# A change to a kernel

A Trainium2 kernel in raw Bass. Each change is traced through the code before it is run; then its result is given, and at the end why.

## The inputs

From the reference program:

~~~python
D_MODEL = 1024
BATCH = 1
SEQ = 256
DEPTH = 2
CTX_LEN = 256
GRID_W = 64
ROPE_BASE = 10000.0
EPS = 1e-6
DA_HEADS = 4
DA_DIM = 64
DA_VDIM = 2 * DA_DIM
Q_BLOCK = 128
SW_HEADS = 8
SW_KV_HEADS = 2
SW_GROUP = SW_HEADS // SW_KV_HEADS
SW_DIM = 64
WINDOW = 128
RT_HEADS = 4
RT_KDIM = 64
RT_VDIM = 128
RT_CHUNK = 128
BRANCH_W = 512
N_BRANCH = 3
SPLIT_SIZES = (
    DA_HEADS * 2 * DA_DIM, DA_HEADS * 2 * DA_DIM, DA_HEADS * DA_VDIM,
    SW_HEADS * SW_DIM, SW_KV_HEADS * SW_DIM, SW_KV_HEADS * SW_DIM,
    RT_HEADS * RT_KDIM, RT_HEADS * RT_KDIM, RT_HEADS * RT_VDIM,
    RT_HEADS * RT_VDIM,
    N_BRANCH * D_MODEL,
)
D_IN = sum(SPLIT_SIZES)
N_EXPERTS = 16
N_GROUPS = 4
EXPERTS_PER_GROUP = N_EXPERTS // N_GROUPS
TOP_K = 2
D_EXPERT = 512
kernel_name = "hybrid_diffusion_trunk_diffattn_swa_retnet_groupmoe"
_drawn_inputs = setup_inputs
def setup_inputs(seed: int = 0) -> dict:
    key = jax.random.key(seed)
    ks = jax.random.split(key, 24)
    nrm = lambda k, shape, s: jax.random.normal(k, shape, jnp.float32) * s
    L, D, E, F = DEPTH, D_MODEL, N_EXPERTS, D_EXPERT
    gamma_logit = jnp.log(2.0 ** (5.0 + jnp.arange(RT_HEADS, dtype=jnp.float32)) - 1.0)
    return {
        "x": nrm(ks[0], (BATCH, SEQ, D), 1.0),
        "c": nrm(ks[1], (BATCH, D), 1.0),
        "ctx": nrm(ks[2], (BATCH, CTX_LEN, D), 1.0),
        "c_ctx": nrm(ks[3], (D,), 1.0),
        "w_ada": nrm(ks[4], (L, D, 6 * D), 0.5 * D ** -0.5),
        "b_ada": nrm(ks[5], (L, 6 * D), 0.01),
        "norm_mix_g": 1.0 + nrm(ks[6], (L, D), 0.05),
        "norm_ffn_g": 1.0 + nrm(ks[7], (L, D), 0.05),
        "w_in": nrm(ks[8], (L, D, D_IN), D ** -0.5),
        "diff_lambda": nrm(ks[9], (L, 4, DA_DIM), 0.1),
        "diff_subln_g": 1.0 + nrm(ks[10], (L, DA_VDIM), 0.05),
        "swa_sink": nrm(ks[11], (L, SW_HEADS), 0.5),
        "ret_decay": gamma_logit + nrm(ks[12], (L, 2, RT_HEADS), 0.1),
        "ret_gn_g": 1.0 + nrm(ks[13], (L, RT_HEADS * RT_VDIM), 0.05),
        "w_branch": nrm(ks[14], (L, N_BRANCH, BRANCH_W, D), BRANCH_W ** -0.5),
        "w_out": nrm(ks[15], (L, D, D), D ** -0.5),
        "router_w": nrm(ks[16], (D, E), D ** -0.5),
        "router_b": nrm(ks[17], (E,), 0.01),
        "w_exp_gate": nrm(ks[18], (L, E, D, F), D ** -0.5),
        "w_exp_up": nrm(ks[19], (L, E, D, F), D ** -0.5),
        "w_exp_down": nrm(ks[20], (L, E, F, D), F ** -0.5),
        "final_g": 1.0 + nrm(ks[21], (D,), 0.05),
    }
def setup_inputs(seed=0):
    import zlib
    import numpy as np
    out = dict(_drawn_inputs(seed))
    spreads = {}
    factors = {'swa_sink': 8.0}
    for name, (base, spread) in spreads.items():
        noise = np.random.default_rng([zlib.crc32(name.encode()), seed]).standard_normal(out[name].shape)
        drawn = base * np.exp(spread * noise) if base else spread * noise
        out[name] = jnp.asarray(drawn.astype(out[name].dtype))
    for name, factor in factors.items():
        out[name] = (out[name] * factor).astype(out[name].dtype)
    return out
~~~

## The kernel

This version passes the check below. Parts that the changes do not touch are left out, as marked.

~~~python
import math
from contextlib import ExitStack
import numpy as np
import concourse.bass as bass
from concourse import mybir
ALU = mybir.AluOpType
ACT = mybir.ActivationFunctionType
AX = mybir.AxisListType
F32 = mybir.dt.float32
BF16 = mybir.dt.bfloat16
I32 = mybir.dt.int32
P = 128
D = 1024
KD = D // P
SEQ = 256
CTX = 256
TOK = CTX + SEQ
NT = TOK // P
XT = CTX // P
DEPTH = 2
GRID_W = 64
EPS = 1e-6
HD = 64
SCALE = HD ** -0.5
DA_H, SW_H, SW_KV, RT_H = 4, 8, 2, 4
WINDOW = P
BW = 512
KB = BW // P
# ... lines 29 to 32 left out
COLS = 256
# ... lines 34 to 38 left out
MODS = 6 * KD
# ... lines 40 to 46 stand in the diff
TAB = 384
def shape_constants():
# ... lines 49 to 51 left out
    rows, cols = (t // GRID_W).astype(np.float32), (t % GRID_W).astype(np.float32)
# ... lines 53 to 75 left out
    return c, r.reshape(P, 8 * TAB)
# ... lines 77 to 83 stand in the diff
    at = 0
# ... lines 85 to 90 left out
        last[s] = key
# ... lines 92 to 95 left out
        ada = iter(range(DIRECT if l == 0 else 0, ADA_TILES))
# ... lines 97 to 101 left out
        ada = iter(range(ADA_TILES))
# ... lines 103 to 117 left out
        at = 2 * first
# ... lines 119 to 123 left out
        self.engine, self.sem, self.n = engine, sem, 0
# ... lines 125 to 128 left out
class Moe:
    def __init__(self, sem, name):
# ... lines 131 to 135 left out
        self.silu = sem(name + "_silu_ready")
# ... lines 137 to 143 left out
        self.rows = sem(name + "_rows_in")
        self.y = sem(name + "_y_out")
def trunk(nc, x, c, ctx, c_ctx, w_ada, b_ada, norm_mix_g, norm_ffn_g, w_in, diff_lambda, diff_subln_g,
          swa_sink, ret_decay, ret_gn_g, w_branch, w_out, router_w, router_b, w_exp_gate, w_exp_up,
# ... lines 148 to 154 stand in the diff
    gate_v = w_exp_gate.rearrange("l e (k p) c -> l e p k c", p=P)
    up_v = w_exp_up.rearrange("l e (k p) c -> l e p k c", p=P)
    down_v = w_exp_down.rearrange("l e (k p) c -> l e p k c", p=P)
# ... lines 158 to 164 stand in the diff
        def sb(name, cols, dt=F32):
            return stack.enter_context(nc.sbuf_tensor(name, [P, cols], dt))
        def sem(name):
            return stack.enter_context(nc.semaphore(name))
        res = sb("residual", NT * D)[:, :].rearrange("p (t d) -> p t d", t=NT)
        hT = sb("hT", KD * TOK)[:, :].rearrange("p (k t) -> p k t", k=KD)
# ... lines 171 to 181 stand in the diff
        lgwork = sb("lgwork", 4 * DEPTH * 2 * RT_H)[:, :].rearrange("p (a n) -> p a n", a=4)
        rw = sb("rw", KD * EXPERTS)[:, :].rearrange("p (k e) -> p k e", e=EXPERTS)
# ... lines 184 to 198 left out
        tri_ones = sb("tri_ones", 2 * P, BF16)
# ... lines 200 to 208 left out
        arena = sb("arena", ARENA)
        def region(at, n):
            assert at + n <= ARENA
            return arena[:, at:at + n]
        def chunks(at, k, n=TOK):
            return region(at, k * n).rearrange("p (k t) -> p k t", k=k)
# ... lines 215 to 223 left out
        oT = [aqT, bqT, chunks(11776, KB)]
        yT = chunks(2048, KD)
# ... lines 226 to 241 stand in the diff
        ffn_row = chunks(18944, 4, D)
# ... lines 243 to 246 left out
        mix_tmp = region(16896, D)
# ... lines 248 to 275 stand in the diff
        xn_turned, h_act, h_dve = sem("xn_turned"), sem("h_kept_act"), sem("h_kept_dve")
# ... lines 277 to 281 left out
        o_ready, o_kept = sem("o_ready"), sem("o_kept")
# ... lines 283 to 293 left out
        picked = [sem(f"results_of_tile{i}_in") for i in range(NT)]
        x_done, f_ready, out_done = sem("x_done"), sem("final_ready"), sem("out_done")
        y_scaled = sem("y_scaled")
        moe = Moe(sem, "moe")
# ... lines 298 to 304 stand in the diff
        rows_of = [1 if first_tile(l) else 2 for l in range(DEPTH)]
        def before(counts, l):
            return sum(counts[:l])
        def projections(l):
            lo = first_tile(l) * P
# ... lines 310 to 329 left out
            rows(CG, cg, BW, first_tile(l), "silu")
            return out
        jobs = [projections(l) for l in range(DEPTH)]
        n_act = [sum(j[6] != "dve" for j in js) for js in jobs]
        n_dve = [sum(j[6] == "dve" for j in js) for js in jobs]
        n_rope = [sum(j[6] in ("rope", "bk") for j in js) for js in jobs]
# ... lines 336 to 352 left out
        n_units = [len(u) for u in units]
# ... lines 354 to 361 left out
        def slot(n):
            s = slots[n][0]
            return ring[:, s * TILE:(s + 1) * TILE]
        def kview(n):
            return slot(n).rearrange("p (k c) -> p k c", k=KD)
        def wide(n):
            return slot(n)[:, 0:KB * COLS].rearrange("p (k c) -> p k c", k=KB)
        def expert_slot(s, k):
# ... lines 370 to 385 stand in the diff
                return (gate_ready if kind == "gate" else br_ready,
# ... lines 387 to 396 left out
        def _(sp):
# ... lines 398 to 404 stand in the diff
                    return in_v[l, :, :, GATES + COLS * j:GATES + COLS * (j + 1)]
                if kind == "branch":
                    return branch_v[l, j // 4, j % 4]
                return out_v[l, j]
            def load(n):
# ... lines 410 to 434 stand in the diff
                    mod_row(l, cnd, 4, ffn_row[:, cnd, :], ffn_in)
# ... lines 436 to 440 left out
                def first_expert(j):
                    for half in range(2):
                        sp.wait_ge(*multiplied(in_slot_before(l, 2 * ws[j] + half)))
# ... lines 444 to 489 left out
            sp.dma_start(fg_row, final_g.partition_broadcast(P)).then_inc(fg_in, 16)
            for t in range(XT, NT):
                sp.wait_ge(f_ready, t - XT + 1)
                sp.dma_start(out[0, P * (t - XT):P * (t - XT + 1), :], h_tok[:, t, :]).then_inc(out_done, 16)
            sp.wait_ge(out_done, 16 * (NT - XT))
        @block.tensor
        def _(pe):
            def product(dst, pairs):
                last = None
                for i, (a, b) in enumerate(pairs):
# ... lines 500 to 530 stand in the diff
            for l in range(DEPTH):
                t0 = first_tile(l)
                lo = t0 * P
                for u in range(NORM):
# ... lines 535 to 540 stand in the diff
                    for i in range(2):
                        last = pe.transpose(ps[:, u % 4, P * i:P * (i + 1)],
                                            xn[:, 2 * cnd + i, P * k:P * (k + 1)], ident)
# ... lines 544 to 549 stand in the diff
                for i, (wt, form, at, width, dst, tok, keep) in enumerate(jobs[l]):
# ... lines 551 to 563 left out
                    def rotate(i, raw):
                        pe.wait_ge(*kept_by(l, i))
                        if rope >= 2:
                            pe.wait_ge(rope_done, rope - 1)
# ... lines 568 to 572 left out
                    pending = (i, dst) if keep in ("rope", "bk") else None
                    if i + 1 == len(jobs[l]) or jobs[l][i + 1][0] != wt:
                        if l == 0:
# ... lines 576 to 583 stand in the diff
                    g = base + i
# ... lines 585 to 628 left out
                def outputs(i):
# ... lines 630 to 655 left out
                    last.then_inc(o_ready, 1)
                pe.wait_ge(proj_act, before(n_act, l + 1))
                pe.wait_ge(proj_dve, before(n_dve, l + 1))
# ... lines 659 to 665 stand in the diff
# ... lines 666 to 671 left out
                pe.wait_ge(o_kept, base + n_units[l])
                for b_n, b in enumerate(BRANCH_ORDER):
                    if b != 1:
                        pe.wait_ge(fin_done, 2 * l + b_n)
# ... lines 676 to 683 left out
                    for m in range(KD):
# ... lines 685 to 696 left out
                        if m == 0:
                            pe.wait_ge(oT_ready, 12 * l + 4 * b_n + 4)
                        if v >= 2:
                            pe.wait_ge(y_acc, v - 1)
                        wb = wide(branch_n)
# ... lines 702 to 709 stand in the diff
# ... lines 710 to 717 left out
                def router(t):
                    pe.wait_ge(h2_act, before(nq, l) + t - t0 + 1)
# ... lines 720 to 724 left out
                for t in range(t0, NT):
# ... lines 726 to 736 left out
                    if t > t0:
# ... lines 738 to 745 stand in the diff
# ... lines 746 to 754 left out
# ... lines 755 to 762 stand in the diff
# ... lines 763 to 806 left out
                with pe.If(largest > CAP):
# ... lines 808 to 811 left out
                    with pe.Fori(0, EXPERTS) as e:
                        with pe.Fori(1, ROUNDS) as r:
# ... lines 814 to 819 left out
# ... lines 820 to 855 stand in the diff
                for t in range(of, to):
# ... lines 857 to 866 left out
            def tile_done(l, i):
                act.wait_ge(x_done, before(nq, l) + i + 1)
            for l in range(DEPTH):
# ... lines 870 to 873 left out
                for cnd in range(2):
                    squares(ready, junk, XT * cnd, XT * (cnd + 1))
# ... lines 876 to 881 stand in the diff
                    act.wait_ge(xn_turned, NORM * l + u + 1)
                    act.activation(hT[:, k, 2 * P * cnd:2 * P * (cnd + 1)], ps[:, u % 4, 0:2 * P], ACT.Identity,
# ... lines 884 to 889 stand in the diff
                def powers(h):
                    if h == 0:
                        act.wait_ge(ret_in, 16 * (l + 1))
# ... lines 893 to 899 left out
# ... lines 900 to 905 stand in the diff
                    if keep == "silu":
# ... lines 907 to 914 stand in the diff
# ... lines 915 to 919 left out
                    if i >= 2 and units[l][i - 2][0] == "c":
                        act.wait_ge(o_ready, g - 1)
                    act.wait_ge(b_max if kind == "b" else a_max, of_kind(l, i, kind))
                    for j in range(2):
                        ins = act.activation(prob[:, g % 2, 512 * j:512 * j + nk], ps[:, 2 * (g % 2) + j, 0:nk], ACT.Exp,
# ... lines 925 to 928 left out
                def keep_turned(i):
# ... lines 930 to 935 left out
                    act.activation(probT[:, 0:n], ps[:, 4, 0:n], ACT.Copy).then_inc(pt_act, 1)
# ... lines 937 to 939 left out
                for i in range(n_units[l]):
                    if i + 1 < n_units[l]:
# ... lines 942 to 947 stand in the diff
                        act.activation(r[:, t0:NT, :], a[:, t0:NT, :], ACT.Sqrt, bias=eps[:, :], scale=1.0 / P)\
                           .then_inc(fin_std, 1)
                for b_n, b in enumerate(BRANCH_ORDER):
                    for j in range(KB):
                        act.wait_ge(o_turned, 12 * l + 4 * b_n + j + 1)
                        src = ps[:, 4 + j % 2, P * t0:TOK]
                        dst = oT[b][:, j, P * t0:TOK]
                        if b == 1:
                            ins = act.activation(dst, src, ACT.Copy)
# ... lines 957 to 972 left out
                def keep_h2(t):
                    act.wait_ge(h2_turned, 2 * (before(nq, l) + t - t0) + 2)
                    act.activation(hT[:, 4:8, P * t:P * (t + 1)],
                                   ps[:, (2 * (t - t0) + 1) % 4, :].rearrange("p (k t) -> p k t", k=4),
                                   ACT.Copy).then_inc(h2_act, 1)
# ... lines 978 to 982 left out
# ... lines 983 to 990 stand in the diff
                                   ACT.Copy).then_inc(m.rowsT_act, 1)
                def expert(m, k, next_rows, y_before):
                    act.wait_ge(m.gate, k)
                    act.activation(silu_e[0:CAP, :], ps[0:CAP, 0, :], ACT.Silu).then_inc(m.silu, 1)
# ... lines 995 to 1024 left out
        def _(dve):
            step = Steps(dve, dve_step)
# ... lines 1027 to 1035 stand in the diff
                step(dve.tensor_tensor(lt, lv[:, :, 0, :], lv[:, :, 1, :], ALU.mult))
# ... lines 1037 to 1053 left out
                step(dve.scalar_tensor_tensor(out=acc, in0=acc, scalar=1.0, in1=s_, op0=ALU.add, op1=ALU.mult))
# ... lines 1055 to 1116 stand in the diff
                    dve.wait_ge(xn_turned, NORM * l + u + 1)
# ... lines 1118 to 1128 left out
                def roped(dst, is_bk, n):
# ... lines 1130 to 1134 left out
                    if is_bk:
                        dve.wait_ge(rope_done, n + 1)
                        for kv in range(SW_KV):
                            for half in range(2):
# ... lines 1139 to 1145 stand in the diff
                        out_ap = dst[:, tok] if form == "T" else dst[:, tok, 0:width]
# ... lines 1147 to 1151 left out
                    pending = (dst, keep == "bk") if keep in ("rope", "bk") else None
                    tile_ends = i + 1 == len(jobs[l]) or jobs[l][i + 1][0] != wt
# ... lines 1154 to 1165 stand in the diff
                    g = base + i
# ... lines 1167 to 1170 left out
                    if kind == "c":
                        if i >= 2:
                            dve.wait_ge(o_ready, g - 1)
# ... lines 1174 to 1279 left out
                for b_n, b in enumerate(BRANCH_ORDER):
                    for m in range(KD):
# ... lines 1282 to 1287 left out
                        else:
                            part = ytmp[:, v % 2, 0:TOK - lo]
                            dve.wait_ge(y_acc, v - 1)
                            step(dve.tensor_tensor(part, sg, br, ALU.mult))
                            dve.tensor_tensor(y, y, part, ALU.add).then_inc(y_acc, 1)
                        if b_n == 0 and m == 1:
# ... lines 1294 to 1301 stand in the diff
                                    ps[:, 2 * (t - t0) % 4, :].rearrange("p (k t) -> p k t", k=4)).then_inc(h2_dve, 1)
                dve.wait_ge(g1_in, 16 * before(rows_of, l + 1))
                for t in range(t0, NT):
                    cnd = int(t >= XT)
# ... lines 1306 to 1362 left out
                    step(dve.tensor_reduce(dest[:, 0:n, j:j + 1], flat(rt_a), AX.X, ALU.add))
# ... lines 1364 to 1373 stand in the diff
                       .then_inc(m.rowsT_dve, 1)
                def expert(m, k, next_rows, y_before):
                    dve.wait_ge(m.silu, k)
# ... lines 1377 to 1420 left out
            for t in range(XT, NT):
                dve.wait_ge(std_ready, roots(DEPTH, t - XT + 1))
                step(dve.reciprocal(rstd[:, t:t + 1], rstd[:, t:t + 1]))
                dve.scalar_tensor_tensor(out=h_tok[:, t, :], in0=res[:, t, :], scalar=rstd[:, t:t + 1],
# ... lines 1425 to 1430 stand in the diff
            pool.dma_start(list_d.rearrange("(p n) o -> p (n o)", p=P), zero_i[:, :]).then_inc(zeroed, 16)
            pool.wait_ge(ids_ready, 1)
            pool.wait_ge(zeroed, 16)
            def gather(m, k, rows):
                pool.dma_start(idx_i[0:CAP, :], rows, allow_slow_non_contiguous=True).then_inc(m.idx, 16)
                pool.wait_ge(m.idx, k * 16)
                pool.sem_inc(pool_step, 1)
                pool.indirect_dma_start(out=rows_e[0:CAP, :], out_offset=None, in_=h_d,
# ... lines 1439 to 1444 stand in the diff
                                                in_offset=bass.IndirectOffsetOnAxis(
# ... lines 1446 to 1476 left out
    shape = (P, n, width)
# ... lines 1478 to 1501 left out
~~~

## The check

Each version is built for the chip and then run in the instruction-level simulator with its race detector on. The run must end, and the outputs must be finite and agree with the reference within bounds. A version can fail by a data race, a semaphore race, a deadlock, NaN or inf, wrong values, a read of memory that it has not written, or a refusal by the build. The simulator fills memory that was never written with NaN and refuses most reads of bytes that still belong to an earlier tile.

## Change 1, to the kernel above

~~~diff
--- before.py
+++ after.py
@@ -40,7 +40,9 @@
 AQ, AK, AV, BQ, BK, BV, CQ, CK, CV, CG, GATES = (int(v) for v in np.cumsum(
     [0, 512, 512, 512, 512, 128, 128, 256, 256, 512, 512]))
 W_IN_TILES = GATES // COLS
-ADA_TILES = MODS * P // COLS
+ADA_GROUPS = 3
+ADA_TILES = ADA_GROUPS * KD
+ADA_W = MODS * P // ADA_GROUPS
 DIRECT = 8
 C_ID, C_COS, C_SIN, C_PERM, C_TRI, C_ONE, C_MUP, C_MLO, C_E, C_PRI, C_END = (int(v) for v in np.cumsum(
     [0, P, SEQ, SEQ, P, P, P, P, P, EXPERTS, EXPERTS]))
@@ -77,7 +79,7 @@
 def first_tile(l):
     return 0 if l < DEPTH - 1 else XT
 def ada_after(j):
-    return min(DIRECT + max(j + 1, 0) + min(j + 1, 2), ADA_TILES)
+    return min(DIRECT + 2 * max(j, 0), ADA_TILES)
 def weight_tiles():
     order, slots, expert_slots = [], [], []
     last, fills = [None] * RING, [0] * RING
@@ -148,7 +150,7 @@
           w_exp_down, final_g, consts, ret_consts, out):
     order, slots, expert_slots = weight_tiles()
     place = {key: n for n, key in enumerate(order)}
-    ada_v = w_ada.rearrange("l (k p) (j c) -> l j p k c", p=P, c=COLS)
+    ada_v = w_ada.rearrange("l (k p) (g c) -> l g k p c", p=P, g=ADA_GROUPS)
     in_v = w_in.rearrange("l (k p) c -> l p k c", p=P)
     branch_v = w_branch.rearrange("l b (k p) (h c) -> l b h p k c", p=P, c=COLS)
     out_v = w_out.rearrange("l (k p) (h c) -> l h p k c", p=P, c=COLS)
@@ -158,7 +160,7 @@
     list_d = nc.dram_tensor("slot_tokens", (TOK * EXPERTS, 1), I32, kind="Internal").ap()
     h_d = nc.dram_tensor("moe_rows", (TOK, D), F32, kind="Internal").ap()
     y_d = nc.dram_tensor("moe_results", (TOK * EXPERTS, D), F32, kind="Internal").ap()
-    mod_d = nc.dram_tensor("mod_rows", (DEPTH, 2 * MODS, P), F32, kind="Internal").ap()
+    mod_d = nc.dram_tensor("mod_rows", (DEPTH, 2, 2 * ADA_W), F32, kind="Internal").ap()
     list_v = list_d.rearrange("(q e) o -> e q o", e=EXPERTS)
     y_v = y_d.rearrange("(q e) d -> e q d", e=EXPERTS)
     with ExitStack() as stack:
@@ -171,11 +173,11 @@
         ring = sb("ring", RING * TILE)
         cst = sb("cst", C_END)
         ret_tab = sb("ret_tab", RT_H * 2 * TAB)[:, :].rearrange("p (h j u) -> p h j u", h=RT_H, j=2)
-        mods = sb("mods", DEPTH * 2 * MODS)[:, :].rearrange("p (l c m) -> p l c m", l=DEPTH, c=2)
-        b_col = sb("b_col", DEPTH * MODS)
-        NCOL = 2 * KD + 4 * KD + DEPTH + DEPTH * KB
+        mods = sb("mods", DEPTH * 2 * 2 * KD)[:, :].rearrange("p (l c m) -> p l c m", l=DEPTH, c=2)
+        gain = sb("gain", DEPTH * 512)[:, :].rearrange("p (l n) -> p l n", l=DEPTH)
+        NCOL = DEPTH + DEPTH * KB
         p_col = sb("p_col", NCOL)
-        condT = sb("condT", KD * 2)[:, :].rearrange("p (k c) -> p k c", c=2)
+        cond = sb("cond", KD * 32)[:, :].rearrange("p (k c) -> p k c", c=32)
         sink = sb("sink", DEPTH * SW_H)
         rbias = sb("rbias", EXPERTS)
         loggam = sb("loggam", DEPTH * 2 * RT_H)
@@ -226,16 +228,18 @@
         sig = chunks(15872, 2, TOK)
         ytmp = chunks(16896, 2)
         xn = chunks(18944, NT, D)
-        junk = region(14336, 512).bitcast(BF16)
+        junk = region(6144, 512).bitcast(BF16)
         ret_c = region(15872, 8 * TAB).rearrange("p (a u) -> p a u", a=4)
         ret_t = chunks(23040, 2, 2 * TAB)
         lam_in = region(0, DEPTH * 4 * HD)
         lam_t = region(512, DEPTH * 2 * HD)
         rows_in = chunks(1024, 2, P)
-        ada_sums = [(chunks(20480, 2, COLS), chunks(24576, 2, COLS)), (chunks(8192, 2, COLS), chunks(18432, 2, COLS))]
-        ada_early = chunks(2048, 2, COLS)
-        def ada_sum(l, j):
-            return ada_early if (l, j) in ((0, 3), (0, 7)) else ada_sums[l][j % 2]
+        bias_at = ((2048, 13824, 14336), (8192, 8704, 9216))
+        mod_at = ((24576, 14848, 15360), (9728, 10240, 10752))
+        def bias_rows(l, g, n=1):
+            return chunks(bias_at[l][g], n, 512)
+        def mod_rows(l, g, n=1):
+            return chunks(mod_at[l][g], n, 512)
         scoreT = region(3072, TOK)
         g_row = chunks(23040, 2, D)
         fg_row = region(18944, D)
@@ -248,28 +252,27 @@
         fin_tmp = region(17920, BW)
         y_tok = region(3072, 2 * NT * D).rearrange("p (t c d) -> p t c d", t=NT, c=2)
         silu_e, hid_e, hidT_e = region(14336, FE), region(14848, FE), chunks(15360, KF, P)
-        mod_sb = sb('mod_sb', P)
         ident = cst[:, C_ID:C_ID + P]
         cosT, sinT = cst[:, C_COS:C_COS + SEQ], cst[:, C_SIN:C_SIN + SEQ]
         perm, ones = cst[:, C_PERM:C_PERM + P], cst[:, C_ONE:C_ONE + P]
         below, every = tri_ones[:, 0:P], tri_ones[:, P:2 * P]
         m_up, m_lo = cst[:, C_MUP:C_MUP + P], cst[:, C_MLO:C_MLO + P]
         e_num, pri = cst[:, C_E:C_E + EXPERTS], cst[:, C_PRI:C_PRI + EXPERTS]
-        PARAMS = 12
-        PC_MIX, PC_FFN = 2 * KD, 2 * KD + DEPTH * KD
-        PC_SUB, PC_GN = 2 * KD + 2 * DEPTH * KD, 2 * KD + 2 * DEPTH * KD + DEPTH
+        PARAMS = 7
+        PC_SUB, PC_GN = 0, DEPTH
         ps = stack.enter_context(nc.psum_tensor("ps", [P, 8, 512], F32))
         param_in, x_in, const_in, ret_in = sem("param_in"), sem("x_in"), sem("const_in"), sem("ret_in")
         slot_in = [sem(f"slot{s}_in") for s in range(RING)]
         expert_in = [sem(f"expert_{name}_in") for name in ("gate", "up", "down")]
-        ada_parts = sem("ada_parts")
         ada_ready = sem("ada_ready")
+        ident_in, cond_in, bias_in = sem("ident_in"), sem("cond_in"), [sem(f"bias{n}_in") for n in range(3)]
+        rows_zeroed, mods_row = sem("rows_zeroed"), sem("mods_row_ready")
         eps_set = sem("eps_set")
         cols_turned, cols_kept = sem("cols_turned"), sem("cols_kept")
         cond_ready, lam_ready = sem("cond_ready"), sem("lam_ready")
         lam_exp, gam_ready = sem("lam_exp"), sem("gam_ready")
-        mods_a, mods_b = sem("mods_a_ready"), sem("mods_b_ready")
-        mods_turned, mods_kept, mods_out = sem("mods_turned"), sem("mods_kept"), sem("mods_out")
+        mods_a = sem("mods_a_ready")
+        mods_turned, mods_out = sem("mods_turned"), sem("mods_out")
         ret_pow, ret_done = sem("ret_pow"), sem("ret_done")
         sq_ready, std_ready, xn_ready = sem("sq_ready"), sem("std_ready"), sem("xn_ready")
         rstd_ready = sem("rstd_ready")
@@ -298,7 +301,7 @@
         more = [Moe(sem, f"more{l}") for l in range(DEPTH)]
         more_w = [[sem(f"more{l}_slot{s}_in") for s in range(3)] for l in range(DEPTH)]
         more_go = [sem(f"more{l}_go") for l in range(DEPTH)]
-        dve_step, pool_step, ada_step = sem("dve_step"), sem("pool_step"), sem("ada_step")
+        dve_step, pool_step = sem("dve_step"), sem("pool_step")
         nq = [NT - first_tile(l) for l in range(DEPTH)]
         def roots(l, n):
             return sum(2 + q for q in nq[:l]) + n
@@ -370,16 +373,12 @@
             return ring[:, 2 * s * TILE:2 * (s + 1) * TILE].rearrange("p (k c) -> p k c", k=k)
         def arrived(eng, n):
             return eng.wait_ge(slot_in[slots[n][0]], 16 * slots[n][1])
-        def direct(l, j):
-            return l == 0 and j < DIRECT and j % 2 == 0
-        def in_parts(l, j):
-            return sum(not direct(m, i) for m in range(l + 1) for i in range(ADA_TILES) if (m, i) <= (l, j))
         GB = 3 * KD
         NORM = 2 * KD
         def multiplied(key):
             kind, l, j = key
             if kind == "ada":
-                return (ada_ready, ADA_TILES * l + j + 1) if direct(l, j) else (ada_parts, in_parts(l, j))
+                return ada_ready, ADA_TILES * l + j + 1
             if kind == "in":
                 return proj_ready, before(n_jobs, l) + sum(job[0] <= j for job in jobs[l])
             if kind in ("gate", "branch"):
@@ -398,7 +397,7 @@
             def source(key):
                 kind, l, j = key
                 if kind == "ada":
-                    return ada_v[l, j]
+                    return ada_v[l, j // KD, j % KD]
                 if kind == "in":
                     return in_v[l, :, :, COLS * j:COLS * (j + 1)]
                 if kind == "gate":
@@ -410,25 +409,23 @@
                 s, _, last = slots[n]
                 if last is not None:
                     sp.wait_ge(*multiplied(last))
-                sp.dma_start(wide(n) if order[n][0] == "branch" else kview(n), source(order[n]))\
+                to = {"branch": wide, "ada": slot}.get(order[n][0], kview)
+                sp.dma_start(to(n), source(order[n]))\
                   .then_inc(slot_in[s], 16)
             def expert_tile(l, e, j, s, arrival):
                 sp.dma_start(expert_slot(s, KF if j == 2 else KD), (gate_v, up_v, down_v)[j][l, e])\
                   .then_inc(arrival, 16)
             def mod_row(l, cond, m, dst, done):
-                src = mod_d[l, cond * MODS + m * KD:cond * MODS + (m + 1) * KD, :].rearrange("k c -> (k c)")
-                sp.dma_start(dst, src.partition_broadcast(P)).then_inc(done, 16)
+                sp.dma_start(dst, mod_d[l, cond, D * (m - 2):D * (m - 1)].partition_broadcast(P)).then_inc(done, 16)
             n = 0
             for l in range(DEPTH):
                 t0 = first_tile(l)
                 conds = (0, 1) if t0 == 0 else (1,)
                 while order[n] != ("out", l, 0):
-                    if n == 2:
-                        sp.wait_ge(param_in, 16 * PARAMS)
                     load(n)
                     n += 1
                 sp.wait_ge(oT_ready, 12 * (l + 1))
-                sp.wait_ge(mods_out, 16 * (l + 1))
+                sp.wait_ge(mods_out, 32 * (l + 1))
                 for cnd in conds:
                     mod_row(l, cnd, 2, g_row[:, cnd, :], g1_in)
                 for cnd in conds:
@@ -500,31 +497,23 @@
                     last = pe.matmul(dst, a, b, start=(i == 0), stop=(i == len(pairs) - 1))
                 return last
             def ada_tile(l, j):
-                if direct(l, j):
-                    n = place[("ada", l, j)]
-                    arrived(pe, n)
-                    w = kview(n)
-                    for i in range(COLS // P):
-                        m = COLS // P * j + i
-                        last = product(ps[:, 7, 2 * m:2 * m + 2],
-                                       [(w[:, k, P * i:P * (i + 1)], condT[:, k, :]) for k in range(KD)])
-                else:
-                    pe.wait_ge(ada_parts, in_parts(l, j))
-                    for i in range(COLS // P):
-                        for cnd in range(2):
-                            at = 2 * (COLS // P * j + i) + cnd
-                            last = pe.matmul(ps[:, 7, at:at + 2], ada_sum(l, j)[:, cnd, P * i:P * (i + 1)], ones[:, 0:2],
-                                             start=True, stop=True)
+                g, k = divmod(j, KD)
+                n = place[("ada", l, j)]
+                if k == 0 and ADA_GROUPS * l + g > 0:
+                    pe.wait_ge(mods_row, ADA_GROUPS * l + g)
+                arrived(pe, n)
+                for c in range(4):
+                    last = pe.matmul(ps[32 * c:32 * (c + 1), 7, :], cond[:, k, :], slot(n)[:, 512 * c:512 * (c + 1)],
+                                     start=(k == 0), stop=(k == KD - 1))
                 last.then_inc(ada_ready, 1)
             def mods_turn(l):
-                pe.wait_ge(mods_b, l + 1)
-                pe.transpose(ps[0:2 * MODS, 6, 0:P], mods[:, l, :, :].rearrange("p c m -> p (c m)"), ident)\
-                  .then_inc(mods_turned, 1)
-            pe.wait_ge(const_in, 16)
-            pe.wait_ge(param_in, 16 * PARAMS)
-            pe.transpose(ps[:, 0, 0:DEPTH * MODS], rows_in[0:DEPTH * MODS, 0, :], ident[0:DEPTH * MODS, 0:DEPTH * MODS])\
-              .then_inc(cols_turned, 1)
-            pe.transpose(ps[:, 1, 0:NCOL], rows_in[0:NCOL, 1, :], ident[0:NCOL, 0:NCOL]).then_inc(cols_turned, 1)
+                pe.wait_ge(mods_row, ADA_GROUPS * l + 1)
+                for q in range(4):
+                    last = pe.transpose(ps[:, 6, P * q:P * (q + 1)], mod_rows(l, 0)[:, 0, P * q:P * (q + 1)], ident)
+                last.then_inc(mods_turned, 1)
+            pe.wait_ge(ident_in, 16)
+            pe.wait_ge(cond_in, 32)
+            pe.transpose(ps[:, 0, 0:2 * KD], rows_in[0:2 * KD, 0, :], ident[0:2 * KD, 0:2 * KD]).then_inc(cols_turned, 1)
             pe.wait_ge(cond_ready, 1)
             for j in range(DIRECT):
                 ada_tile(0, j)
@@ -535,6 +524,8 @@
                     cnd, k = divmod(u, KD)
                     if k == 0:
                         pe.wait_ge(xn_ready, NT * l + 2 * cnd + 2)
+                    if u == 4 and l == 0:
+                        mods_turn(0)
                     if u >= 4:
                         v = NORM * l + u - 4
                         pe.wait_ge(h_act if v % 2 else h_dve, v // 2 + 1)
@@ -544,6 +535,9 @@
                     last.then_inc(xn_turned, 1)
                 pe.wait_ge(h_act, KD * (l + 1))
                 pe.wait_ge(h_dve, KD * (l + 1))
+                if l == 0:
+                    pe.wait_ge(param_in, 16 * PARAMS)
+                    pe.transpose(ps[:, 6, 0:NCOL], rows_in[0:NCOL, 1, :], ident[0:NCOL, 0:NCOL]).then_inc(cols_turned, 1)
                 rope = before(n_rope, l)
                 pending = None
                 ada = DIRECT
@@ -576,8 +570,6 @@
                             while ada < ada_after(wt - 1):
                                 ada_tile(0, ada)
                                 ada += 1
-                if l == 0:
-                    mods_turn(0)
                 base = before(n_units, l)
                 def scores(i):
                     kind, h, t = units[l][i]
@@ -659,7 +651,8 @@
                 pe.wait_ge(rope_done, before(n_rope, l + 1))
                 pe.wait_ge(bk_done, l + 1)
                 if l == 0:
-                    pe.wait_ge(mods_kept, 1)
+                    pe.wait_ge(mods_row, ADA_GROUPS)
+                    pe.wait_ge(cols_kept, 1)
                 scores(0)
                 scores(1)
                 for i in range(n_units[l]):
@@ -702,8 +695,14 @@
                         last = product(ps[:, 2 + v % 2, lo:TOK],
                                        [(wb[:, k, P * (m % 2):P * (m % 2 + 1)], oT[b][:, k, lo:TOK]) for k in range(KB)])
                         last.then_inc(br_ready, 1)
-                        if l + 1 < DEPTH and KD * b_n + m:
-                            ada_tile(l + 1, KD * b_n + m - 1)
+                        if l + 1 < DEPTH:
+                            j = KD * b_n + m - 1
+                            if j == KD + 2:
+                                mods_turn(l + 1)
+                            if j >= 0:
+                                ada_tile(l + 1, j)
+                            if j == ADA_TILES - 2:
+                                ada_tile(l + 1, j + 1)
                 def turn_h2(t):
                     pe.wait_ge(h2_ready, before(nq, l) + t - t0 + 1)
                     for half in range(2):
@@ -738,8 +737,6 @@
                         turn_h2(t - 1)
                     if t > t0 + 1:
                         router(t - 2)
-                if l + 1 < DEPTH:
-                    ada_tile(l + 1, ADA_TILES - 1)
                 router(NT - 2)
                 turn_h2(NT - 1)
                 router(NT - 1)
@@ -755,8 +752,9 @@
                 product(ps[:, 5, 64:64 + EXPERTS], [(every, assign[:, s, :]) for s in range(nq[l])])\
                     .then_inc(placed, 1)
                 pe.wait_ge(count_ready, l + 1)
-                if l == 0:
-                    mods_turn(1)
+                if l + 1 < DEPTH:
+                    pe.wait_ge(mods_row, ADA_GROUPS * (l + 2))
+                    pe.wait_ge(mods_a, l + 2)
                 def turn_rows(m, k):
                     pe.wait_ge(m.rows, k * 16)
                     for j in range(KD):
@@ -820,36 +818,47 @@
                             pe.wait_ge(m.y_dve, k)
                             pe.nop().then_inc(more_go[l], 1)
                 pe.nop()
-        def keep_mods(act, l):
-            act.wait_ge(mods_turned, l + 1)
-            act.activation(mod_sb[0:2 * MODS, :], ps[0:2 * MODS, 6, 0:P], ACT.Copy).then_inc(mods_kept, 1)
-            act.wait_ge(mods_kept, l + 1)
-            act.dma_start(mod_d[l], mod_sb[0:2 * MODS, :]).then_inc(mods_out, 16)
+        def quarters(rows, cnd):
+            return rows[cnd:P:32]
+        def store_mods(act, l):
+            act.wait_ge(mods_row, ADA_GROUPS * (l + 1))
+            for cnd in range(2):
+                act.dma_start(mod_d[l, cnd, :].rearrange("(g c n) -> c g n", g=2, c=4),
+                              quarters(mod_rows(l, 1, 2), cnd)).then_inc(mods_out, 16)
+        def load_bias(act, l, g, n, done):
+            for cnd in range(2):
+                act.dma_start(quarters(bias_rows(l, g, n), cnd),
+                              b_ada[l, ADA_W * g:ADA_W * (g + n)].rearrange("(g c n) -> c g n", g=n, c=4)).then_inc(done, 16)
         @block.scalar
         def _(act):
-            act.dma_start(cst[:, :], consts).then_inc(const_in, 16)
-            act.dma_start(rows_in[0:DEPTH * MODS, 0, :], b_ada.rearrange("l (m c) -> (l m) c", c=P)).then_inc(param_in, 16)
-            at = 0
-            for src in (c.rearrange("b (k c) -> (b k) c", c=P), c_ctx.rearrange("(k c) -> k c", c=P),
-                        norm_mix_g.rearrange("l (k c) -> (l k) c", c=P), norm_ffn_g.rearrange("l (k c) -> (l k) c", c=P),
-                        diff_subln_g, ret_gn_g.rearrange("l (k c) -> (l k) c", c=P)):
-                act.dma_start(rows_in[at:at + src.shape[0], 1, :], src).then_inc(param_in, 16)
-                at += src.shape[0]
-            for dst, src in ((sink[:, :], swa_sink.rearrange("l h -> (l h)")), (rbias[:, :], router_b),
-                             (loggam[:, :], ret_decay.rearrange("l f h -> (l f h)")),
-                             (lam_in, diff_lambda.rearrange("l a d -> (l a d)"))):
-                act.dma_start(dst, src.partition_broadcast(P)).then_inc(param_in, 16)
-            act.dma_start(rw, router_w.rearrange("(k p) e -> p k e", p=P)).then_inc(param_in, 16)
-            act.wait_ge(cols_turned, 2)
-            act.activation(b_col[:, :], ps[:, 0, 0:DEPTH * MODS], ACT.Copy).then_inc(cols_kept, 1)
-            for cnd, at in ((0, KD), (1, 0)):
-                ins = act.activation(condT[:, :, cnd], ps[:, 1, at:at + KD], ACT.Silu)
-                if cnd == 1:
-                    ins.then_inc(cond_ready, 1)
-            act.activation(p_col[:, :], ps[:, 1, 0:NCOL], ACT.Copy).then_inc(cols_kept, 1)
+            act.dma_start(rows_in[0:KD, 0, :], c_ctx.rearrange("(k c) -> k c", c=P)).then_inc(cond_in, 16)
+            act.dma_start(rows_in[KD:2 * KD, 0, :], c.rearrange("b (k c) -> (b k) c", c=P)).then_inc(cond_in, 16)
+            act.dma_start(cst[:, 0:P], consts[:, 0:P]).then_inc(ident_in, 16)
             act.dma_start(res[:, 0:XT, :], ctx.rearrange("b (t p) d -> p (b t) d", p=P)).then_inc(x_in, 16)
             act.dma_start(res[:, XT:NT, :], x.rearrange("b (t p) d -> p (b t) d", p=P)).then_inc(x_in, 16)
-            act.dma_start(ret_c, ret_consts.rearrange("p (a u) -> p a u", a=4)).then_inc(ret_in, 16)
+            act.wait_ge(rows_zeroed, 4)
+            load_bias(act, 0, 0, 1, bias_in[0])
+            for cnd in range(2):
+                for at, src in ((0, norm_ffn_g), (P // 2, norm_mix_g)):
+                    act.dma_start(gain[at + cnd:at + P // 2:32],
+                                  src.rearrange("l (c n) -> c l n", c=2)).then_inc(bias_in[0], 16)
+            act.wait_ge(cols_turned, 1)
+            for cnd, at in ((1, 0), (0, KD)):
+                ins = act.activation(cond[:, :, 1 - cnd], ps[:, 0, at:at + KD], ACT.Silu)
+            ins.then_inc(cond_ready, 1)
+            def late_params():
+                act.dma_start(cst[:, P:C_END], consts[:, P:C_END]).then_inc(const_in, 16)
+                at = 0
+                for src in (diff_subln_g, ret_gn_g.rearrange("l (k c) -> (l k) c", c=P)):
+                    act.dma_start(rows_in[at:at + src.shape[0], 1, :], src).then_inc(param_in, 16)
+                    at += src.shape[0]
+                for dst, src in ((sink[:, :], swa_sink.rearrange("l h -> (l h)")), (rbias[:, :], router_b),
+                                 (loggam[:, :], ret_decay.rearrange("l f h -> (l f h)")),
+                                 (lam_in, diff_lambda.rearrange("l a d -> (l a d)"))):
+                    act.dma_start(dst, src.partition_broadcast(P)).then_inc(param_in, 16)
+                act.dma_start(rw, router_w.rearrange("(k p) e -> p k e", p=P)).then_inc(param_in, 16)
+                load_bias(act, 0, 1, 2, bias_in[1])
+                act.dma_start(ret_c, ret_consts.rearrange("p (a u) -> p a u", a=4)).then_inc(ret_in, 16)
             sq = 0
             def squares(ready, junk_at, of, to=NT):
                 nonlocal sq
@@ -876,6 +885,8 @@
                     act.wait_ge(rstd_ready, 2 * l + cnd + 1)
                     for t in range(XT * cnd, XT * (cnd + 1)):
                         act.activation(xn[:, t, :], res[:, t, :], ACT.Copy, scale=rstd[:, t:t + 1]).then_inc(xn_ready, 1)
+                if l == 0:
+                    late_params()
                 act.wait_ge(mods_a, l + 1)
                 for u in range(1, NORM, 2):
                     cnd, k = divmod(u, KD)
@@ -884,6 +895,8 @@
                                    bias=mods[:, l, cnd, k:k + 1], scale=mods[:, l, cnd, KD + k:KD + k + 1])\
                        .then_inc(h_act, 1)
                 if l == 0:
+                    act.wait_ge(cols_turned, 2)
+                    act.activation(p_col[:, :], ps[:, 6, 0:NCOL], ACT.Copy).then_inc(cols_kept, 1)
                     act.wait_ge(lam_ready, 1)
                     act.activation(lam[:, 4:8], lam[:, 0:4], ACT.Exp).then_inc(lam_exp, 1)
                     act.activation(lgwork[:, 1, :], lgwork[:, 0, :], ACT.Exp).then_inc(lam_exp, 1)
@@ -900,6 +913,10 @@
                 for i, (wt, form, at, width, dst, tok, keep) in enumerate(jobs[l]):
                     if 1 <= wt <= RT_H and jobs[l][i - 1][0] != wt:
                         powers(wt - 1)
+                    if (l, wt) == (0, W_IN_TILES - 3) and jobs[l][i - 1][0] != wt:
+                        store_mods(act, 0)
+                    if (l, keep) == (0, "silu") and jobs[l][i - 1][6] != "silu":
+                        act.wait_ge(mods_out, 32)
                     if keep == "dve":
                         continue
                     act.wait_ge(proj_ready, before(n_jobs, l) + i + 1)
@@ -907,8 +924,6 @@
                         act.activation(dst[:, tok, :], ps[:, i % 4, 0:width], ACT.Silu).then_inc(proj_act, 1)
                     else:
                         act.activation(dst[:, tok], ps[:, i % 4, 0:tok.stop - tok.start], ACT.Copy).then_inc(proj_act, 1)
-                if l == 0:
-                    keep_mods(act, 0)
                 base = before(n_units, l)
                 def exps(i):
                     kind, h, t = units[l][i]
@@ -942,6 +957,9 @@
                         keep_turned(i + 1)
                     if i + 2 < n_units[l]:
                         exps(i + 2)
+                if l + 1 < DEPTH:
+                    act.wait_ge(o_ready, base + n_units[l])
+                    load_bias(act, l + 1, 0, 3, bias_in[2])
                 def branch_roots():
                     act.wait_ge(fin_sq, 2 * (l + 1))
                     for a, r in ((ssc, rsc), (ssh, rsh)):
@@ -983,8 +1001,8 @@
                 act.wait_ge(logits, before(nq, l + 1))
                 act.activation(scoreT[0:EXPERTS, 0:P * nq[l]], ps[0:EXPERTS, 6, 0:P * nq[l]], ACT.Sigmoid)\
                    .then_inc(scored, 1)
-                if l == 0:
-                    keep_mods(act, 1)
+                if l + 1 < DEPTH:
+                    store_mods(act, l + 1)
                 def keep_rows(m, k):
                     act.wait_ge(m.rowsT, k)
                     act.activation(rowsT_e[:, 0:4, 0:CAP], ps[:, 2, :].rearrange("p (k t) -> p k t", k=4)[:, :, 0:CAP],
@@ -1027,9 +1045,9 @@
             def bc(ap, *shape):
                 return ap.broadcast_to(shape)
             dve.memset(eps[:, :], EPS).then_inc(eps_set, 1)
-            dve.wait_ge(const_in, 16)
-            dve.tensor_copy(tri_ones[:, :], cst[:, C_TRI:C_TRI + 2 * P])
             def mixers_constants():
+                dve.wait_ge(const_in, 16)
+                dve.tensor_copy(tri_ones[:, :], cst[:, C_TRI:C_TRI + 2 * P])
                 dve.wait_ge(param_in, 16 * PARAMS)
                 lv = lam_in.rearrange("p (n a d) -> p n a d", a=2, d=HD)
                 lt = lam_t.rearrange("p (n d) -> p n d", d=HD)
@@ -1055,62 +1073,42 @@
                 step(dve.tensor_scalar(acc, acc, 2.0, None, ALU.mult))
                 dve.scalar_tensor_tensor(out=loggam[:, :], in0=loggam[:, :], scalar=0.0, in1=acc,
                                          op0=ALU.min, op1=ALU.subtract).then_inc(gam_ready, 1)
-                dve.wait_ge(cols_kept, 2)
+                dve.wait_ge(cols_kept, 1)
                 for l in range(DEPTH):
                     init = 0.8 - 0.6 * math.exp(-0.3 * l)
                     step(dve.tensor_scalar(p_col[:, PC_SUB + l:PC_SUB + l + 1], p_col[:, PC_SUB + l:PC_SUB + l + 1],
                                            1.0 - init, None, ALU.mult))
-            def modulation(l, lo, hi, scale_at, gain_at, done):
-                m = mods[:, l, :, lo:hi]
-                src = ps[:, 7, 0:2 * MODS].rearrange("p (m c) -> p c m", c=2)[:, :, lo:hi]
-                b = b_col[:, MODS * l + lo:MODS * l + hi].unsqueeze(1)
-                step(dve.tensor_tensor(m, src, bc(b, P, 2, hi - lo), ALU.add))
-                m = mods[:, l, :, scale_at:scale_at + KD]
-                g = p_col[:, gain_at + KD * l:gain_at + KD * (l + 1)].unsqueeze(1)
-                dve.scalar_tensor_tensor(out=m, in0=m, scalar=1.0, in1=bc(g, P, 2, KD), op0=ALU.add, op1=ALU.mult)\
-                   .then_inc(done, 1)
+            def modulation(l, g):
+                if l:
+                    dve.wait_ge(bias_in[2], 32)
+                else:
+                    dve.wait_ge(bias_in[min(g, 1)], 32 if g else 96)
+                dve.wait_ge(ada_ready, ADA_TILES * l + KD * (g + 1))
+                row = mod_rows(l, g)[:, 0, :]
+                ins = dve.tensor_tensor(row, ps[:, 7, :], bias_rows(l, g)[:, 0, :], ALU.add)
+                if g != 1:
+                    step(ins)
+                    part = slice(P // 2, P) if g == 0 else slice(0, P // 2)
+                    ins = dve.scalar_tensor_tensor(out=row[part, :], in0=row[part, :], scalar=1.0, in1=gain[part, l, :],
+                                                   op0=ALU.add, op1=ALU.mult)
+                ins.then_inc(mods_row, 1)
+            def keep_mods(l):
+                dve.wait_ge(mods_turned, l + 1)
+                dve.tensor_copy(mods[:, l, :, :].rearrange("p r (c q) -> p r c q", c=4),
+                                ps[:, 6, :].rearrange("p (q c r) -> p r c q", q=4, c=4)[:, 0:2, :, :]).then_inc(mods_a, 1)
             def inverse_roots(l, cnd):
                 dve.wait_ge(std_ready, roots(l, cnd + 1))
                 part = rstd[:, XT * cnd:XT * (cnd + 1)]
                 dve.reciprocal(part, part).then_inc(rstd_ready, 1)
-            ada_steps = 0
-            def ada_tile(l, j):
-                nonlocal ada_steps
-                if direct(l, j):
-                    return
-                n = place[("ada", l, j)]
-                arrived(dve, n)
-                last = j - 4 if l == 0 and j < DIRECT else j - 2
-                if last >= 0:
-                    dve.wait_ge(ada_ready, ADA_TILES * l + last + 1)
-                for k in range(KD):
-                    for cnd in range(2):
-                        acc, w, by = ada_sum(l, j)[:, cnd, :], kview(n)[:, k, :], condT[:, k, cnd:cnd + 1]
-                        if k == 0:
-                            ins = dve.tensor_scalar(acc, w, by, None, ALU.mult)
-                        else:
-                            dve.wait_ge(ada_step, ada_steps - 1)
-                            ins = dve.scalar_tensor_tensor(out=acc, in0=w, scalar=by, in1=acc, op0=ALU.mult, op1=ALU.add)
-                        if (k, cnd) == (KD - 1, 1):
-                            ins.then_inc(ada_parts, 1)
-                        else:
-                            ins.then_inc(ada_step, 1)
-                            ada_steps += 1
             for l in range(DEPTH):
                 t0 = first_tile(l)
                 lo = P * t0
                 if l == 0:
-                    dve.wait_ge(cond_ready, 1)
-                    for j in range(DIRECT // 2):
-                        ada_tile(0, j)
-                if l == 0:
                     inverse_roots(0, 0)
                 inverse_roots(l, 1)
                 if l == 0:
-                    for j in range(DIRECT // 2, DIRECT):
-                        ada_tile(0, j)
-                    dve.wait_ge(ada_ready, DIRECT)
-                    modulation(0, 0, 2 * KD, KD, PC_MIX, mods_a)
+                    modulation(0, 0)
+                    keep_mods(0)
                 dve.wait_ge(mods_a, l + 1)
                 for u in range(0, NORM, 2):
                     cnd, k = divmod(u, KD)
@@ -1139,7 +1137,7 @@
                                 ins = dve.tensor_copy(bkT[HD * half:HD * (half + 1), kv, :],
                                                       dst[HD * kv:HD * (kv + 1), :])
                                 step(ins) if (kv, half) != (1, 1) else ins.then_inc(bk_done, 1)
-                rope, pending, ada = before(n_rope, l), None, DIRECT
+                rope, pending = before(n_rope, l), None
                 for i, (wt, form, at, width, dst, tok, keep) in enumerate(jobs[l]):
                     if keep == "dve":
                         dve.wait_ge(proj_ready, before(n_jobs, l) + i + 1)
@@ -1154,12 +1152,9 @@
                     if tile_ends and 1 <= wt <= RT_H:
                         table(wt - 1)
                     if l == 0 and tile_ends:
-                        while ada < ada_after(wt):
-                            ada_tile(0, ada)
-                            ada += 1
-                if l == 0:
-                    dve.wait_ge(ada_ready, ADA_TILES)
-                    modulation(0, 2 * KD, MODS, 4 * KD, PC_FFN, mods_b)
+                        for g in range(1, ADA_GROUPS):
+                            if ada_after(wt - 2) < KD * (g + 1) <= ada_after(wt - 1):
+                                modulation(0, g)
                 base = before(n_units, l)
                 def maxima(i):
                     kind, h, t = units[l][i]
@@ -1294,8 +1289,12 @@
                             finish(2)
                         if b_n == 0 and m == 3:
                             finish(0)
-                        if l + 1 < DEPTH:
-                            ada_tile(l + 1, KD * b_n + m)
+                        if l + 1 < DEPTH and m == 1 and b_n > 0:
+                            modulation(l + 1, b_n - 1)
+                        if l + 1 < DEPTH and (b_n, m) == (1, 4):
+                            keep_mods(l + 1)
+                if l + 1 < DEPTH:
+                    modulation(l + 1, ADA_GROUPS - 1)
                 def keep_h2(t):
                     dve.wait_ge(h2_turned, 2 * (before(nq, l) + t - t0) + 1)
                     dve.tensor_copy(hT[:, 0:4, P * t:P * (t + 1)],
@@ -1364,10 +1363,6 @@
                 dve.tensor_copy(dest_i[:, 0:2 * n], dest[:, 0:n, :].rearrange("p t j -> p (t j)")).then_inc(dest_ready, 1)
                 step(dve.tensor_reduce(top[:, 0, 0:1], ps[:, 5, 64:64 + EXPERTS], AX.X, ALU.max))
                 dve.tensor_copy(count_i[:, :], top[:, 0, 0:1]).then_inc(count_ready, 1)
-                if l + 1 < DEPTH:
-                    dve.wait_ge(ada_ready, ADA_TILES * (l + 2))
-                    modulation(l + 1, 0, 2 * KD, KD, PC_MIX, mods_a)
-                    modulation(l + 1, 2 * KD, MODS, 4 * KD, PC_FFN, mods_b)
                 def keep_rows(m, k):
                     dve.wait_ge(m.rowsT, k)
                     dve.tensor_copy(rowsT_e[:, 4:8, 0:CAP], ps[:, 3, :].rearrange("p (k t) -> p k t", k=4)[:, :, 0:CAP])\
@@ -1425,6 +1420,10 @@
                                          in1=fg_row, op0=ALU.mult, op1=ALU.mult).then_inc(f_ready, 1)
         @block.gpsimd
         def _(pool):
+            pool.memset(cond[:, :, :], 0).then_inc(rows_zeroed, 1)
+            pool.memset(bias_rows(0, 0)[:, 0, :], 0).then_inc(rows_zeroed, 1)
+            pool.memset(gain[:, :, :], 0).then_inc(rows_zeroed, 1)
+            pool.memset(bias_rows(0, 1, 2), 0).then_inc(rows_zeroed, 1)
             pool.memset(zero_i[:, :], 0).then_inc(zero_ready, 1)
             pool.iota(tok_i[:, :], pattern=[[P, NT]], base=0, channel_multiplier=1).then_inc(ids_ready, 1)
             pool.wait_ge(zero_ready, 1)
@@ -1439,6 +1438,8 @@
                                         in_offset=bass.IndirectOffsetOnAxis(ap=idx_i[0:CAP, 0:1], axis=0))\
                     .then_inc(m.rows, 16)
             def pick(l, results):
+                if l + 1 < DEPTH:
+                    pool.wait_ge(mods_out, 32 * (l + 2))
                 for i in range(nq[l]):
                     for j in range(2):
                         pool.indirect_dma_start(out=y_tok[:, i, j, :], out_offset=None, in_=results,
~~~

### Trace

Step 1. The diff in order.
- Constants: `ADA_GROUPS = 3`, `ADA_TILES` stays 24, `ADA_W` = 2048, and `ada_after` has a new slope.
- DRAM: `ada_v` is viewed by group and k, and `mod_d` becomes (2, 2, 4096).
- SBUF: `mods` shrinks, `gain` and `cond` are new, and `b_col`, `condT` and `mod_sb` go.
- Arena: `junk` moves from 14336 to 6144. Bias rows sit at 2048, 13824, 14336 and at 8192, 8704, 9216. Mod rows sit at 24576, 14848, 15360 and at 9728, 10240, 10752.
- Semaphores: `ident_in`, `cond_in`, `bias_in`, `rows_zeroed` and `mods_row` are new; `ada_parts`, `mods_b`, `mods_kept` and `ada_step` go.
- SP: ada tiles load into a flat slot, `mod_row` slices change, and the `mods_out` wait is 32 per layer.
- PE: ada work is four 32-column matmuls into bank 7; `mods_turn` uses bank 6 in new places; the parameter transpose moves to bank 6.
- ACT: parameter loads are split, and `store_mods` and `load_bias` are added.
- DVE: ada sums go, and `modulation` works by group with `keep_mods`.
- Pool: four memsets, and a `mods_out` wait in `pick`.

Step 2. Do the new matmuls compute the right rows? `cond[:, k, :]` is [128, 32] and the moving slice is [128, 512]. The output is partitions 32c to 32c+31 of bank 7, exactly 2 KiB. The PSUM page of the Trainium skill says that `first_mm` clears the bank on the written quadrants only, so the four groups open at once in bank 7 stay apart. Start falls on k=0 and stop on k=7.

Step 3. Are the unused columns of `cond` defined? Pool zeroes all of it, and ACT writes columns 0 and 1 after `act.wait_ge(rows_zeroed, 4)`. The pair ((1, 0), (0, KD)) puts `c_ctx` (rows 0 to 7) in column 0 and `c` in column 1, which are the old meanings of cnd.

Step 4. Layout of the modulation. Partition 32c+cnd holds columns 2048g+512c onward. Group 0 has shift in c=0,1 and scale in c=2,3; `part` is 64:128 and the mix gain sits at P//2. Group 2 has ffn scale in c=0,1; `part` is 0:64 and the ffn gain sits at 0. After the transposes, column 128q+32c+r on partition i is model column 512c+128q+i, so m = 4c+q, which is the order `keep_mods` writes. In `mod_d`, m=2..5 lie at D*(m-2). The values agree.

Step 5. Counts. `bias_in[0]` gets 2 bias and 4 gain DMAs, 96, which is awaited. `bias_in[1]` and `bias_in[2]` get 32 each. Parameters: 2 + 4 + 1 = 7 = `PARAMS`. `mods_out` is 32 after layer 0 and 64 after layer 1, matching SP and `pick`.

Step 6. Can the layer-0 ada schedule lock? GATES = 3840, so there are 15 tiles. `ada_after(3)` = 14, `ada_after(4)` = 16 and `ada_after(8)` = 24. PE reaches 16 tiles at the end of wt=5, where DVE runs `modulation(0, 1)`. PE's tile 16 at wt=6 waits for `mods_row` 2, which that call gives. Group 2 closes at wt=9, ahead of `store_mods` at wt=12. No cycle is visible.

Step 7. Layer 1's ada during the branches. Tile (1, 7) is issued at b_n=1, m=0, and `modulation(1, 0)` runs at b_n=1, m=1. Tile 8 is issued after the m=1 product and waits for `mods_row` 4. DVE needs `ada_ready` 32 and the m=1 product, both already issued. `mods_turn(1)` comes at j=10 (m=3) and `keep_mods(1)` at m=4. The last trip issues j=22 and 23, then DVE runs group 2. This drains too.

Step 8. Layer-0 start. PE issues four turns in banks 0 to 3, then `mods_turn(0)` before its first h wait. DVE runs `keep_mods(0)` before keeping h, so the cycle is avoided. PE's parameter transpose into bank 6 waits for `h_dve` 8, which follows DVE's bank 6 read.

Step 9. PE no longer waits on `const_in`, yet it reads `perm`. DMA issue order on ACT's queue alone does not prove that `perm` has arrived. DVE waits on `const_in` at the top of `mixers_constants`, ACT waits on `lam_ready` before its jobs, and PE's `rotate` waits through `kept_by`. That chain orders the read, provided the left-out call site follows the h loop, which ACT's `lam_ready` wait fits.

Step 10. New regions in layer 0. Bias rows 13824..14848 and mod rows 14848..15872 stop where `ret_c` begins. The silu jobs come behind `act.wait_ge(mods_out, 32)`, so the stores have finished reading. Mod rows of layer 1, 9728..11264, lie inside `y_tok`; `pick` gained a wait on `mods_out` 64 for that. The bias rows at 8192 are loaded after `o_ready`; who held those bytes is in lines left out.

Step 11. What else lies where `junk` now is? `junk` covers 6144..6656. `y_tok` starts at 3072 with 2048 columns per tile, so tile 1, j=1 starts at 3072 + 2048 + 1024 = 6144. The two coincide: `junk` is the first half of `y_tok[:, 1, 1, :]`. The old place, 14336, lay beyond the end of `y_tok` at 11264.

Step 12. Is `junk` written while that row is live? `squares(ready, junk, XT * cnd, XT * (cnd + 1))` runs for both layers. In layer 1 its inputs are residual tiles finished by layer 0's combination, which has nq[0] = 4 tiles. `tile_done(l, i)` waits only for `x_done` at i+1, that is, one tile. With tile 0 done (`x_done` = 1), ACT may square `res` tile 0 and write 6144..6656, while DVE still has to read `y_tok[:, 1, 1, :]` for tile 1. ACT and DVE are separate engines, and the new code puts no wait between them. The `mods_out` wait in `pick` guards an earlier use, not this one. The body of `ready` (lines 870 to 873) and the combination loop are left out; only a wait for all tiles before the first square would close this, and the per-tile argument of `tile_done` speaks against that.

Step 13. Could it show first as wrong values? If ACT overwrote the row before DVE read it, token tile 1 would gain squared residuals. The race detector reports the unordered pair in either timing, so the race comes first.

Step 14. Weighing. The arithmetic, counts and handshakes of the new modulation hold where printed. The relocation of `junk` onto tile 1's second expert result has no printed line that orders it against the readers in layer 1. The forecast is a data race between ACT's square output and the access to `y_tok` tile 1, with some doubt left by the unseen `ready`.

Verdict before the run: it fails with a data race (chance of passing: 33 in 100).

### Result

The version failed with a data race.

~~~text
RaceCondition: Single-core race (core 0)
WRITE(arena) without proper synchronization with prior op READ(arena) which is DVE instruction #662, but this WRITE is only synchronized with DVE instructions through #659.
Prior Instruction I-6793 : DVE TensorTensor wait:S[dve_step]>=271 out=[dt.float32@residual_set+1024:[[4096, 128], [1, 1024]]] in=[dt.float32@residual_set+1024:[[4096, 128], [1, 1024]], dt.float32@arena_set+6144:[[25088, 128], [1, 1024]]] op=AluOpType.add  update:S[x_done]++1
Current Instruction I-5093 : ACT Activation wait:S[sq_ready]>=8 out=[dt.bfloat16@arena_set+12288:[[50176, 128], [1, 1024]], dt.float32@ss_set:[[4, 128], [1, 1]]] in=[dt.float32@residual_set:[[4096, 128], [1, 1024]], 0, 1, 0] func=ActivationFunctionType.Square  update:S[sq_ready]++1
~~~

## Trying a fix

Steps 11 and 12 found it: bf16 offset 12288 is float column 6144, where `junk` now lies. ACT's square of `residual` tile 0 overwrites what DVE #662 reads for tile 1; ACT is synchronized only through #659. Outside layer 0's opening squares, `junk` can return to 14336.

~~~diff
--- before.py
+++ after.py
@@ -229,5 +229,6 @@
         ytmp = chunks(16896, 2)
         xn = chunks(18944, NT, D)
-        junk = region(6144, 512).bitcast(BF16)
+        junk = region(14336, 512).bitcast(BF16)
+        first_junk = region(6144, 512).bitcast(BF16)
         ret_c = region(15872, 8 * TAB).rearrange("p (a u) -> p a u", a=4)
         ret_t = chunks(23040, 2, 2 * TAB)
@@ -882,5 +883,5 @@
                         tile_done(l - 1, t - first_tile(l - 1))
                 for cnd in range(2):
-                    squares(ready, junk, XT * cnd, XT * (cnd + 1))
+                    squares(ready, junk if l else first_junk, XT * cnd, XT * (cnd + 1))
                     act.wait_ge(rstd_ready, 2 * l + cnd + 1)
                     for t in range(XT * cnd, XT * (cnd + 1)):
~~~

The opening squares of layer 1 write 14336 to 14848, beyond the end of `y_tok` at 11264, as in the passing kernel. Layer 0 keeps 6144, clear of the new bias rows. Any left-out use of `junk` also returns to its old place, after layer 0's bias rows are spent. No count or space total changes. The remaining risk is a second fault in layer 1 or at the end that this race hid. Chance of passing: 85 in 100.

The patched version passed the check.

The run confirms that 14336 for `junk` past layer 0's opening squares passes; the patched version was not run on a chip. It cures the fault, since tile 1's row is no longer a target, and adds no wait. It gives up the single home of `junk`: only those opening squares keep the change's move to 6144. What the forecast says of left-out uses of `junk` is a guess at lines not printed.

## Why change 1 failed

The rule that decides the case comes from the code and the run: a wait on one tile's `x_done` orders nothing about a later tile's read. Before the change no order was needed for this pair, because `junk` stood at 14336, beyond the end of `y_tok` at 3072 + 8192 = 11264. The Trainium skill's architecture page calls unsynchronised concurrent access by independent engines a real hazard, so a chip could add overwritten bytes to residual tile 1; not run there.

The trace in hindsight. Steps 11 and 12 decided it. Step 12 rested in part on the left-out body of `ready` and the combination loop; the result settles that no wait for tile 1's adds stands before the first square of layer 1. Step 12 went too far in saying that only a wait for all tiles would close this. The bytes at 6144 belong to tile 1's row alone, and the add that reads them raises `x_done` for tile 1, so a wait for `x_done` at 2 before the first square would do. Step 9's call site and step 10's earlier holders of 8192 rested on left-out lines; the patched version keeps both arrangements and passes in the simulator.

To carry over. When a scratch output is moved inside a shared arena, list every view that covers its new bytes, across the layer boundary too, and check that the writer's wait covers the last use, read or write, of exactly those bytes rather than an earlier tile's completion.
